# A change to a kernel

A Trainium2 kernel in Tile. Each change is traced through the code before it is run; then its result is given, and at the end why.

## The inputs

From the reference program:

~~~python
D_MODEL = 1024
BATCH = 1
SEQ = 1024
DEPTH = 2
CHUNK = 64
N_MIXERS = 3
ALPHA = (2.0 * DEPTH) ** 0.25
BETA = (8.0 * DEPTH) ** -0.25
LN_EPS = 1e-5
RMS_EPS = 1e-6
SC_WIDTH = 3
MLA_HEADS = 8
QK_NOPE = 128
QK_ROPE = 64
V_HEAD = 128
Q_LORA = 3 * D_MODEL // 8
KV_LORA = D_MODEL // 4
ROPE_THETA = 10000.0
Q_BLOCK = 128
CONF_WIDTH = 31
D_FF = 4 * D_MODEL
N_A = len(range(0, DEPTH, N_MIXERS))
N_B = len(range(1, DEPTH, N_MIXERS))
N_C = len(range(2, DEPTH, N_MIXERS))
kernel_name = "hybrid_chunk_causal_deepnorm_trunk"
_drawn_inputs = setup_inputs
def setup_inputs(seed: int = 0) -> dict:
    key = jax.random.key(seed)
    ks = iter(jax.random.split(key, 40))
    D = D_MODEL
    gain = lambda shape: 1.0 + 0.02 * jax.random.normal(next(ks), shape, jnp.float32)
    bias = lambda shape: 0.02 * jax.random.normal(next(ks), shape, jnp.float32)
    return {
        "x": jax.random.normal(next(ks), (BATCH, SEQ, D), jnp.float32),
        "sc_w_in": _normal(next(ks), (N_A, D, 3 * D), D),
        "sc_conv_w": _normal(next(ks), (N_A, SC_WIDTH, D), SC_WIDTH),
        "sc_w_out": _normal(next(ks), (N_A, D, D), D, BETA),
        "mla_w_dq": _normal(next(ks), (N_B, D, Q_LORA), D),
        "mla_g_q": gain((N_B, Q_LORA)),
        "mla_w_uq": _normal(next(ks), (N_B, Q_LORA, MLA_HEADS * (QK_NOPE + QK_ROPE)), Q_LORA),
        "mla_w_dkv": _normal(next(ks), (N_B, D, KV_LORA + QK_ROPE), D),
        "mla_g_kv": gain((N_B, KV_LORA)),
        "mla_w_uk": _normal(next(ks), (N_B, KV_LORA, MLA_HEADS, QK_NOPE), KV_LORA),
        "mla_w_uv": _normal(next(ks), (N_B, KV_LORA, MLA_HEADS, V_HEAD), KV_LORA, BETA),
        "mla_w_o": _normal(next(ks), (N_B, MLA_HEADS * V_HEAD, D), MLA_HEADS * V_HEAD, BETA),
        "cf_w_pw1": _normal(next(ks), (N_C, D, 2 * D), D),
        "cf_b_pw1": bias((N_C, 2 * D)),
        "cf_dw_w": _normal(next(ks), (N_C, CONF_WIDTH, D), CONF_WIDTH),
        "cf_dw_b": bias((N_C, D)),
        "cf_norm_g": gain((N_C, D)),
        "cf_norm_b": bias((N_C, D)),
        "cf_w_pw2": _normal(next(ks), (N_C, D, D), D, BETA),
        "cf_b_pw2": bias((N_C, D)),
        "ff_w1": _normal(next(ks), (DEPTH, D, D_FF), D, BETA),
        "ff_w2": _normal(next(ks), (DEPTH, D_FF, D), D_FF, BETA),
        "ln_mix_g": gain((DEPTH, D)),
        "ln_mix_b": bias((DEPTH, D)),
        "ln_ff_g": gain((DEPTH, D)),
        "ln_ff_b": bias((DEPTH, D)),
    }
def setup_inputs(seed=0):
    import zlib
    import numpy as np
    out = dict(_drawn_inputs(seed))
    spreads = {}
    factors = {'mla_w_dq': 3.478,
     'mla_g_q': 8.0,
     'mla_w_uq': 3.49,
     'mla_w_dkv': 2.8,
     'mla_g_kv': 8.0,
     'mla_w_uk': 3.812}
    for name, (base, spread) in spreads.items():
        noise = np.random.default_rng([zlib.crc32(name.encode()), seed]).standard_normal(out[name].shape)
        drawn = base * np.exp(spread * noise) if base else spread * noise
        out[name] = __import__('jax').numpy.asarray(drawn.astype(out[name].dtype))
    for name, factor in factors.items():
        out[name] = (out[name] * factor).astype(out[name].dtype)
    return out
~~~

## The kernel

This version passes the check below.

~~~python
import concourse.bass as bass
import concourse.tile as tile
from concourse import mybir
from concourse.masks import make_identity
from concourse._compat import with_exitstack
F32 = mybir.dt.float32
F32R = mybir.dt.float32r
AF = mybir.ActivationFunctionType
ALU = mybir.AluOpType
AX = mybir.AxisListType
P = 128
T = 1024
D = 1024
NT = T // P
NK = D // P
HB = 512
HEADS = 8
DEPTH = 2
ALPHA = (2.0 * DEPTH) ** 0.25
LN_EPS = 1e-5
RMS_EPS = 1e-6
Q_LORA = 384
KV_LORA = 256
DFF = 4096
NF = DFF // P
SCALE = (128 + 64) ** -0.5
NEG = -3.0e38
GV_LN = 0
GV_CONV = 48
GV_GQ = 72
GV_GKV = 75
GV_N = 77
@with_exitstack
def trunk_kernel(ctx, tc, x, xT, w_sci, w_sco, w_lat, w_qk, w_rv, w_o, w_f1, w_f2, gvec, grow, rope, out):
    nc = tc.nc
    sb = ctx.enter_context(tc.tile_pool(name="sb", bufs=1))
    banks = []
    nb = [8]
    def psum(name):
        return tc.tile_pool(name=name, bufs=1, space=bass.MemoryType.PSUM, reuse_waits="tile")
    dr = ctx.enter_context(tc.tile_pool(name="dr", bufs=1, space=bass.MemoryType.DRAM))
    work = []
    def stage_pool(name):
        pool = tc.tile_pool(name=name, bufs=1, reuse_waits="tile")
        work.append(pool.__enter__())
        return pool
    NACT = 34
    def act1(dtype=F32R):
        return sb.tile([P, 2 * HB], dtype, tag="act", bufs=NACT, name="act")
    def act():
        t = act1()
        return t[:, 0:HB], t[:, HB:2 * HB]
    def tmp(w=T):
        return work[-1].tile([P, w], F32, tag="tmp", bufs=4, name="tmp")
    def row(w=HB):
        return sb.tile([P, w], F32, tag="row", bufs=4, name="row")
    def stat(w=8):
        return sb.tile([P, w], F32, tag="stat", bufs=6, name="stat")
    def xrt():
        return act1(F32)
    def psA():
        return banks[-1].tile([P, T], F32, tag="pA", bufs=2, name="pA")
    def psB():
        return banks[-1].tile([P, HB], F32, tag="pB", bufs=nb[0], name="pB")
    def split(src, hi, lo):
        nc.scalar.copy(hi, src)
        nc.vector.tensor_tensor(lo, src, hi.bitcast(F32), op=ALU.subtract)
    def wpair():
        t = work[-1].tile([P, 2 * T], F32R, tag="w", bufs=5, name="w")
        return t[:, 0:T], t[:, T:2 * T]
    def hbt():
        return work[-1].tile([P, HB], F32, tag="half", bufs=14, name="half")
    def fpair():
        t = work[-1].tile([P, 2 * HB], F32R, tag="fp", bufs=8, name="fp")
        return t[:, 0:HB], t[:, HB:2 * HB]
    def piece(src, w=T):
        wh, wl = wpair()
        for a in range(0, w, HB):
            b = min(w, a + HB)
            raw = work[-1].tile([P, HB], F32, tag="raw", bufs=2, name="raw")
            nc.sync.dma_start(raw[:, 0:b - a], src[:, a:b])
            split(raw[:, 0:b - a], wh[:, a:b], wl[:, a:b])
        return wh, wl
    def mm3(ps, lhs, rhs, first, last):
        (lh, ll), (rh, rl) = lhs, rhs
        nc.tensor.matmul(ps, lh, rh, start=first, stop=False)
        nc.tensor.matmul(ps, lh, rl, start=False, stop=False)
        nc.tensor.matmul(ps, ll, rh, start=False, stop=last)
    def cols(pr, a, b):
        return pr[0][:, a:b], pr[1][:, a:b]
    ident = sb.tile([P, P], F32, name="ident")
    make_identity(nc, ident)
    ones = sb.tile([P, 1], F32, name="ones")
    nc.vector.memset(ones, 1.0)
    gv = sb.tile([P, GV_N], F32, name="gv")
    nc.gpsimd.dma_start(gv, gvec)
    eps = sb.tile([P, 1], F32, name="eps")
    nc.vector.memset(eps, LN_EPS)
    warm = stat()
    nc.scalar.activation(warm[:, 0:1], eps, AF.Sqrt)
    def proj(ps, wp, k0, nk, rhs):
        for k in range(nk):
            mm3(ps, cols(wp, k0 + k * P, k0 + (k + 1) * P), rhs[k], k == 0, k == nk - 1)
    def token_out(t, lhs, wps, xr, first):
        n = len(lhs)
        c = slice((t % 4) * P, (t % 4 + 1) * P)
        for d in range(2):
            s = slice(d * HB, (d + 1) * HB)
            ps = psB()
            for i in range(n):
                lh, ll = lhs[i]
                mm3(ps, (lh[:, c], ll[:, c]), cols(wps[i], d * HB, (d + 1) * HB), i == 0, i == n - 1)
            if first:
                nc.vector.scalar_tensor_tensor(xr[:, s], xr[:, s], ALPHA, ps, op0=ALU.mult, op1=ALU.add)
            else:
                nc.vector.tensor_tensor(xr[:, s], xr[:, s], ps, op=ALU.add)
    def newton(r, v, t):
        nc.vector.tensor_tensor(t, r, r, op=ALU.mult)
        nc.vector.tensor_tensor(t, t, v, op=ALU.mult)
        nc.vector.tensor_scalar(t, t, -0.5, 1.5, op0=ALU.mult, op1=ALU.add)
        nc.vector.tensor_tensor(r, r, t, op=ALU.mult)
    def ln_stats(xr):
        s = stat(24)
        st = s[:, 0:12].rearrange("p (a b) -> p a b", a=2)
        for d in range(2):
            nc.vector.bn_stats(st[:, d], xr[:, d * HB:(d + 1) * HB])
        mv = s[:, 12:14]
        nc.vector.bn_aggr(mv, st)
        var, r, t = mv[:, 1:2], s[:, 14:15], s[:, 15:16]
        nc.scalar.activation(t, var, AF.Sqrt, bias=eps)
        nc.vector.reciprocal(r, t)
        nc.vector.tensor_scalar(t, var, LN_EPS, r, op0=ALU.add, op1=ALU.mult)
        nc.vector.tensor_scalar(t, t, r, -0.5, op0=ALU.mult, op1=ALU.mult)
        nc.vector.tensor_scalar(r, t, 1.5, r, op0=ALU.add, op1=ALU.mult)
        return mv[:, 0:1], r, s
    def ln_z(xr):
        mu, r, _ = ln_stats(xr)
        nc.vector.tensor_scalar(xr, xr, mu, r, op0=ALU.subtract, op1=ALU.mult)
    def ln_T(l, half, k, xrs, y, cut):
        ps = psB()
        for j in range(4):
            nc.tensor.transpose(ps[:, j * P:(j + 1) * P], xrs[half * 4 + j][:, k * P:(k + 1) * P], ident)
        nc.scalar.activation(y, ps, AF.Identity, scale=gv[:, l * 16 + k:l * 16 + k + 1],
                             bias=gv[:, l * 16 + 8 + k:l * 16 + 9 + k])
        if not cut:
            return None
        h, lo = act()
        split(y, h, lo)
        return h, lo
    def ln_rows(l):
        gr = []
        for i in range(2):
            for d in range(2):
                r = row()
                nc.gpsimd.dma_start(r, grow[2 * l + i:2 * l + i + 1, d * HB:(d + 1) * HB].broadcast_to([P, HB]))
                gr.append(r)
        return gr
    def ln_affine(xr, gr, engs):
        for d in range(2):
            s = slice(d * HB, (d + 1) * HB)
            engs[d].tensor_tensor(xr[:, s], xr[:, s], gr[d], op=ALU.mult)
            engs[d].tensor_tensor(xr[:, s], xr[:, s], gr[2 + d], op=ALU.add)
    class Stage:
        def __init__(self, keep):
            self.xt = [[None] * NK, [None] * NK]
            self.keep = keep
            self.y = [None] * NK
            self.todo = []
        def pump(self, n):
            for _ in range(min(n, len(self.todo))):
                self.todo.pop(0)()
        def add_T(self, l, half, xrs, order=range(NK)):
            def mk(k):
                def f():
                    if self.keep:
                        if self.y[k] is None:
                            self.y[k] = act1(F32)
                        y = self.y[k][:, half * HB:(half + 1) * HB]
                    else:
                        y = act1(F32)[:, 0:HB]
                    self.xt[half][k] = ln_T(l, half, k, xrs, y, not (self.keep and half and k < 4))
                return f
            self.todo += [mk(k) for k in order]
    def last_chunk(l, lhs_of, wps, xrs, first, zs):
        st = Stage(True)
        for t in range(NT):
            token_out(t, lhs_of(t), wps, xrs[t], first)
            ln_z(xrs[t])
            nc.gpsimd.dma_start(zs[t * P:(t + 1) * P], xrs[t])
            if t == 3:
                st.add_T(l, 0, xrs)
            if t > 3:
                st.pump(4)
        st.add_T(l, 1, xrs, (4, 5, 6, 7, 0, 1, 2, 3))
        return st
    NPAIR = NF // 2
    LEAD = 4
    def ffn(l, lnl, st, zs, hs, out_l, finish):
        xc = {1: st.xt[0][0:4], 2: st.xt[0][4:8]}
        raw = {}
        s1w = {}
        held = {}
        def load(p):
            raw[p] = [act1(F32), act1(F32)]
            for i in range(2):
                nc.sync.dma_start(raw[p][i], w_f1[l, p + NPAIR * i])
        def sums(p):
            (a11, a12), (a21, a22) = [(r[:, 0:HB], r[:, HB:T]) for r in raw[p]]
            s1 = s1w[p] = hbt()
            nc.gpsimd.tensor_tensor(s1, a21, a22, op=ALU.add)
            nc.gpsimd.tensor_tensor(a21, a11, a21, op=ALU.subtract)
            nc.gpsimd.tensor_tensor(a11, s1, a11, op=ALU.subtract)
            nc.gpsimd.tensor_tensor(a12, a12, a11, op=ALU.subtract)
        def operand(p, k):
            r1, r2 = raw[p]
            src = {1: r1[:, 0:HB], 2: r1[:, HB:T], 3: r1[:, HB:T], 4: r2[:, HB:T], 5: s1w.get(p),
                   6: r1[:, 0:HB], 7: r2[:, 0:HB]}[k]
            wh, wl = fpair()
            split(src, wh, wl)
            return wh, wl
        def product(p, k):
            wp = operand(p, k)
            ps = psB()
            for j in range(4):
                mm3(ps, cols(wp, j * P, (j + 1) * P), xc[k][j], j == 0, j == 3)
            return ps
        def add(o, a, b, op=ALU.add):
            nc.vector.tensor_tensor(o, a, b, op=op)
        def begin(p):
            s1 = hbt()
            nc.scalar.copy(s1, product(p, 1))
            c11 = hbt()
            add(c11, s1, product(p, 2))
            held[p] = [s1, c11, None]
        def rest(p):
            s1, c11, c12 = held.pop(p)
            ps = product(p, 6)
            if c12 is None:
                u2 = hbt()
                add(u2, s1, ps)
                u3 = hbt()
                add(u3, u2, product(p, 7))
                ps = product(p, 5)
                add(u2, u2, ps)
                c22 = hbt()
                add(c22, u3, ps)
                add(u2, u2, product(p, 3))
                c12 = u2
            else:
                add(c12, c12, ps)
                u3 = s1
                add(u3, s1, ps)
                add(u3, u3, product(p, 7))
                ps = product(p, 5)
                add(c12, c12, ps)
                c22 = hbt()
                add(c22, u3, ps)
            c21 = u3
            add(c21, u3, product(p, 4), ALU.subtract)
            a11, a21, a12, a22 = c11, c12, c21, c22
            for a in (a11, a21, a22, a12):
                nc.scalar.activation(a, a, AF.Relu)
                nc.scalar.activation(a, a, AF.Square)
            s1 = hbt()
            add(s1, a21, a22)
            s2 = hbt()
            add(s2, s1, a11, ALU.subtract)
            s3 = a21
            add(s3, a11, a21, ALU.subtract)
            s4 = hbt()
            add(s4, a12, s2, ALU.subtract)
            for k, a in ((1, a11), (4, a22), (5, s1), (6, s2), (7, s3), (2, a12), (3, s4)):
                nc.gpsimd.dma_start(hs[k, p], a)
        def combine(j):
            b11, b12 = st.y[j][:, 0:HB], st.y[j][:, HB:T]
            b21, b22 = st.y[j + 4][:, 0:HB], st.y[j + 4][:, HB:T]
            for k, o, a, b in ((5, b11, b12, b11), (7, b12, b22, b12), (6, b22, b22, b11), (4, b21, b22, b21)):
                (nc.gpsimd if k == 7 else nc.vector).tensor_tensor(o, a, b, op=ALU.subtract)
                h, lo = act()
                split(o, h, lo)
                xc.setdefault(k, []).append((h, lo))
        for p in range(LEAD):
            load(p)
        for p in range(LEAD):
            begin(p)
            st.pump(2)
            sums(p)
        st.pump(len(st.todo))
        xc[3] = st.xt[1][4:8]
        for p in range(LEAD):
            held[p][2] = hbt()
            add(held[p][2], held[p][0], product(p, 3))
            combine(p)
        for p in range(LEAD):
            rest(p)
            raw.pop(p)
        for p in range(LEAD, NPAIR):
            load(p)
            begin(p)
            sums(p)
            rest(p)
            raw.pop(p)
        gr = ln_rows(lnl)
        xrs = []
        for t in range(NT):
            xr = xrt()
            nc.sync.dma_start(xr, zs[t * P:(t + 1) * P])
            ln_affine(xr, gr, (nc.gpsimd, nc.gpsimd))
            xrs.append(xr)
        ta = [act1(F32) for _ in range(NPAIR // 2)]
        tb = [act1(F32) for _ in range(NPAIR // 2)]
        st2 = Stage(False)
        def second(k, p):
            sl = slice((p % 2) * HB, (p % 2 + 1) * HB)
            a, b = ta[p // 2][:, sl], tb[p // 2][:, sl]
            r, c = {1: (0, 0), 2: (1, 0), 5: (0, 1), 6: (1, 1), 3: (1, 1), 7: (0, 1), 4: (1, 0)}[k]
            w = a if k == 1 else b if k == 3 else hbt()
            nc.sync.dma_start(w, w_f2[l, p + NPAIR * r, :, c * HB:(c + 1) * HB])
            if k == 5:
                nc.gpsimd.tensor_tensor(a, w, a, op=ALU.subtract)
                w = a
            elif k == 6:
                nc.gpsimd.tensor_tensor(a, w, a, op=ALU.subtract)
                w = a
            elif k == 7:
                nc.gpsimd.tensor_tensor(b, b, w, op=ALU.subtract)
                w = b
            elif k == 4:
                nc.gpsimd.tensor_tensor(a, a, w, op=ALU.subtract)
                w = a
            wp = fpair()
            split(w, *wp)
            return wp
        parts = {1: ((0, 0), (0, 1), (1, 0), (1, 1)), 2: ((0, 0),), 5: ((0, 1), (1, 1)),
                 6: ((0, 1), (1, 0), (1, 1)), 3: ((0, 1),), 7: ((1, 0), (1, 1)), 4: ((1, 0),)}
        for k in (1, 2, 5, 6, 3, 7, 4):
            pss = [psB() for _ in range(4)]
            for p in range(NPAIR):
                hr = hbt()
                nc.sync.dma_start(hr, hs[k, p])
                hh, hl = act()
                split(hr, hh, hl)
                wp = second(k, p)
                for j in range(4):
                    c = slice(j * P, (j + 1) * P)
                    mm3(pss[j], (hh[:, c], hl[:, c]), wp, p == 0, p == NPAIR - 1)
                if k in (7, 4) and p >= 3:
                    st2.pump(1)
            for j in range(4):
                for i, d in parts[k]:
                    o = xrs[4 * i + j][:, d * HB:(d + 1) * HB]
                    if k == 1:
                        nc.vector.scalar_tensor_tensor(o, o, ALPHA, pss[j], op0=ALU.mult, op1=ALU.add)
                    else:
                        nc.vector.tensor_tensor(o, o, pss[j], op=ALU.subtract if k == 4 else ALU.add)
                if k in (3, 4):
                    finish(4 * (k == 4) + j, xrs)
            if k in (3, 4) and out_l is not None:
                st2.add_T(out_l, int(k == 4), xrs)
        return st2, xrs
    scope = psum("p0")
    banks.append(scope.__enter__())
    stage = stage_pool("s0")
    zs = [dr.tile([T, D], F32, name="z%d" % i) for i in range(2)]
    hs = {(k, p): dr.tile([P, HB], F32, name="h%d_%d" % (k, p)) for k in range(1, 8) for p in range(NPAIR)}
    xt0 = [[None] * NK, [None] * NK]
    xraw = []
    def load_xt(half, k):
        if half == 0:
            xraw.append(act1(F32))
        r = xraw[k][:, half * HB:(half + 1) * HB]
        nc.scalar.dma_start(r, xT[k * P:(k + 1) * P, half * HB:(half + 1) * HB])
    def split_xt(half, k):
        r = xraw[k][:, half * HB:(half + 1) * HB]
        h, lo = act()
        split(r, h, lo)
        xt0[half][k] = (h, lo)
    def gate(c, half, psc, psh, psb, carry):
        cy = tmp()
        ct, y = cy[:, 0:HB], cy[:, HB:T]
        nc.scalar.copy(ct, psc)
        u = row(HB + 2)
        if half == 0:
            nc.vector.memset(u[:, 0:2], 0.0)
        else:
            nc.vector.tensor_copy(u[:, 0:2], carry[:, HB:HB + 2])
        nc.vector.tensor_tensor(u[:, 2:HB + 2], ct, psh, op=ALU.mult)
        w = lambda i: gv[:, GV_CONV + 8 * i + c:GV_CONV + 8 * i + c + 1]
        nc.vector.tensor_scalar(y, u[:, 0:HB], w(0), None, op0=ALU.mult)
        nc.vector.scalar_tensor_tensor(y, u[:, 1:HB + 1], w(1), y, op0=ALU.mult, op1=ALU.add)
        nc.vector.scalar_tensor_tensor(y, u[:, 2:HB + 2], w(2), y, op0=ALU.mult, op1=ALU.add)
        nc.vector.tensor_tensor(y, y, psb, op=ALU.mult)
        h, lo = act()
        split(y, h, lo)
        return (h, lo), u
    yt = {}
    wraw = [act1(F32) for _ in range(3)]
    wps = [wpair() for _ in range(3)]
    for q in range(4):
        sl = slice(q * 256, (q + 1) * 256)
        load_xt(0, 2 * q)
        for i, m in enumerate((8, 16, 0)):
            nc.sync.dma_start(wraw[i][:, sl], w_sci[m][:, sl])
        load_xt(0, 2 * q + 1)
        split_xt(0, 2 * q)
        for i in range(3):
            split(wraw[i][:, sl], wps[i][0][:, sl], wps[i][1][:, sl])
        split_xt(0, 2 * q + 1)
    for k in range(NK):
        load_xt(1, k)
    for k in range(NK):
        split_xt(1, k)
    carry = None
    for half in range(2):
        pss = [psB() for _ in range(3)]
        for k in range(NK):
            for i in range(3):
                mm3(pss[i], cols(wps[i], k * P, (k + 1) * P), xt0[half][k], k == 0, k == NK - 1)
        yt[0, half], carry = gate(0, half, *pss, carry)
    xrs = [xrt() for _ in range(NT)]
    for t in range(NT):
        nc.vector.tensor_copy(xrs[t][:, 0:1], carry[:, 0:1])
        nc.gpsimd.dma_start(xrs[t], x[t * P:(t + 1) * P])
    def sc_channel(c):
        wp = [piece(w_sci[m]) for m in (8 + c, 16 + c, c)]
        carry = None
        for half in range(2):
            pss = [psB() for _ in range(3)]
            for i in range(3):
                proj(pss[i], wp[i], 0, NK, xt0[half])
            yt[c, half], carry = gate(c, half, *pss, carry)
    for c in range(1, 5):
        sc_channel(c)
    wso = [piece(w_sco[i]) for i in range(4)]
    for t in range(NT):
        token_out(t, [yt[i, t // 4] for i in range(4)], wso, xrs[t], True)
    for c in range(5, 8):
        sc_channel(c)
    wso = [piece(w_sco[4 + i]) for i in range(4)]
    st = last_chunk(0, lambda t: [yt[4 + i, t // 4] for i in range(4)], wso, xrs, False, zs[0])
    stage.__exit__(None, None, None)
    stage = stage_pool("s1")
    spill = dr.tile([T, D], F32, name="spill")
    def keep_z(t, xrs):
        ln_z(xrs[t])
        nc.gpsimd.dma_start(spill[t * P:(t + 1) * P], xrs[t])
    st, xrs = ffn(0, 0, st, zs[0], hs, 1, keep_z)
    stage.__exit__(None, None, None)
    stage = stage_pool("s2")
    XT = st.xt
    lat = {}
    acc = {}
    def latent(i, half, wp):
        ps = psB()
        proj(ps, wp, 0, NK, XT[half])
        if i == 5:
            return ps
        hs = slice(half * HB, (half + 1) * HB)
        if half == 0:
            lat[i] = act1(F32)
            if i in (0, 3):
                acc[i // 3] = act1(F32)
        lat[i, half] = lat[i][:, hs]
        nc.scalar.copy(lat[i, half], ps)
        a = acc[i // 3][:, hs]
        if i in (0, 3):
            nc.scalar.activation(a, ps, AF.Square)
        else:
            sq = tmp(HB)
            nc.scalar.activation(sq, ps, AF.Square)
            nc.vector.tensor_tensor(a, a, sq, op=ALU.add)
    def rms_rstd(g, half, n):
        ps = psB()
        for j in range(4):
            c = half * HB + j * P
            nc.tensor.matmul(ps[:, j:j + 1], acc[g][:, c:c + P], ones, start=True, stop=True)
        s = stat(24)
        v, r, t = s[:, 0:4], s[:, 4:8], s[:, 8:12]
        nc.vector.tensor_scalar(v, ps[:, 0:4], 1.0 / n, RMS_EPS, op0=ALU.mult, op1=ALU.add)
        nc.scalar.activation(t, v, AF.Sqrt)
        nc.vector.reciprocal(r, t)
        newton(r, v, t)
        return r
    def rms_scale(rs, half, ids, gcol):
        r = psB()
        for j in range(4):
            nc.tensor.matmul(r[:, j * P:(j + 1) * P], rs[:, j:j + 1].broadcast_to([P, P]), ident,
                             start=True, stop=True)
        o = []
        for j, i in enumerate(ids):
            y = tmp(HB)
            nc.vector.scalar_tensor_tensor(y, lat[i, half], gv[:, gcol + j:gcol + j + 1], r,
                                           op0=ALU.mult, op1=ALU.mult)
            h, lo = act()
            split(y, h, lo)
            o.append((h, lo))
        return o
    lw = [piece(w_lat[i]) for i in range(3)]
    for i in range(3):
        latent(i, 0, lw[i])
        st.pump(4)
    for i in range(3):
        latent(i, 1, lw[i])
    ropes = []
    for i in range(2):
        for half in range(2):
            r = row()
            nc.gpsimd.dma_start(r, rope[i, :, half * HB:(half + 1) * HB])
            ropes.append(r)
    def rotate(ps, half):
        ab = tmp()
        a, b = ab[:, 0:HB], ab[:, HB:T]
        for j in range(4):
            k = j ^ 1
            nc.scalar.copy(b[j * 32:(j + 1) * 32], ps[k * 32:(k + 1) * 32])
        nc.vector.tensor_tensor(a, ropes[half], ps, op=ALU.mult)
        nc.vector.tensor_tensor(b, b, ropes[2 + half], op=ALU.mult)
        nc.vector.tensor_tensor(a, a, b, op=ALU.add)
        return a
    lw = [piece(w_lat[i]) for i in range(3, 6)]
    kpe = []
    latent(3, 0, lw[0])
    rs = [rms_rstd(0, half, Q_LORA) for half in range(2)]
    latent(3, 1, lw[0])
    cq = [rms_scale(rs[half], half, (0, 1, 2), GV_GQ) for half in range(2)]
    for half in range(2):
        latent(4, half, lw[1])
    for half in range(2):
        ps = latent(5, half, lw[2])
        if half == 0:
            rs = [rms_rstd(1, i, KV_LORA) for i in range(2)]
        h, lo = act()
        split(rotate(ps, half), h, lo)
        kpe.append((h, lo))
    ckv = [rms_scale(rs[half], half, (3, 4), GV_GKV) for half in range(2)]
    hw = {}
    qn, kn, qp, vv = {}, {}, {}, {}
    def evac(ps):
        h, lo = act()
        split(ps, h, lo)
        return h, lo
    def load_qk(h):
        hw["qk", h] = piece(w_qk[h], 640)
    def load_rv(j):
        hw["rv", j] = piece(w_rv[j], 896)
    def do_q(h, half):
        ps = psB()
        proj(ps, hw["qk", h], 0, 3, cq[half])
        qn[h, half] = evac(ps)
    def do_k(h, half):
        ps = psB()
        proj(ps, hw["qk", h], 384, 2, ckv[half])
        kn[h, half] = evac(ps)
    def do_rope(j, half):
        ps = psB()
        proj(ps, hw["rv", j], 0, 3, cq[half])
        a = rotate(ps, half)
        for e in range(2):
            s, o = slice(64 * e, 64 * e + 64), slice(64 - 64 * e, 128 - 64 * e)
            if half == 0:
                qp[2 * j + e] = act1()
            t = qp[2 * j + e][:, half * HB:(half + 1) * HB]
            nc.scalar.copy(t[s], a[s])
            nc.vector.tensor_tensor(t[o], a[s], t[s].bitcast(F32), op=ALU.subtract)
            qp[2 * j + e, half] = t
    def do_v(j, i):
        ps = psB()
        for n in range(2):
            kb = 2 * i + n
            for k in range(2):
                ch, cl = ckv[kb // 4][k]
                c = slice((kb % 4) * P, (kb % 4 + 1) * P)
                mm3(ps[:, n * 256:(n + 1) * 256], (ch[:, c], cl[:, c]),
                    cols(hw["rv", j], 384 + 256 * k, 640 + 256 * k), k == 0, k == 1)
        vv[j, i] = evac(ps)
    def proj_units(h):
        u = [lambda: load_qk(h)]
        if h % 2 == 0:
            u.append(lambda: load_rv(h // 2))
        u += [lambda half=half: do_q(h, half) for half in range(2)]
        if h % 2 == 0:
            u += [lambda half=half: do_rope(h // 2, half) for half in range(2)]
        u += [lambda half=half: do_k(h, half) for half in range(2)]
        if h % 2 == 0:
            u += [lambda i=i: do_v(h // 2, i) for i in range(4)]
        return u
    def score(h, qb):
        L = (qb + 1) * P
        ps = psB() if L <= HB else psA()
        c = slice((qb % 4) * P, (qb % 4 + 1) * P)
        qh, ql = (a[:, c] for a in qn[h, qb // 4])
        qr = qp[h, qb // 4][:, c]
        for half in range(2):
            n = min(max(L - half * HB, 0), HB)
            if n == 0:
                continue
            n = max(n, 256)
            o = ps[:, half * HB:half * HB + n]
            kh, kl = (a[:, 0:n] for a in kn[h, half])
            rh, rl = (a[:, 0:n] for a in kpe[half])
            nc.tensor.matmul(o, qh, kh, start=True, stop=False)
            nc.tensor.matmul(o, qh, kl, start=False, stop=False)
            nc.tensor.matmul(o, ql, kh, start=False, stop=False)
            nc.tensor.matmul(o, qr, rh, start=False, stop=False)
            nc.tensor.matmul(o, qr, rl, start=False, stop=True)
        nc.vector.memset(ps[0:64, L - 64:L], NEG)
        s = stat()
        nc.vector.reduce_max(s[:, 0:1], ps[:, 0:L], axis=AX.X)
        nc.vector.tensor_scalar(s[:, 1:2], s[:, 0:1], -SCALE, None, op0=ALU.mult)
        p = tmp()
        nc.scalar.activation(p[:, 0:L], ps[:, 0:L], AF.Exp, bias=s[:, 1:2], scale=SCALE, accum_out=s[:, 2:3])
        nc.vector.reciprocal(s[:, 3:4], s[:, 2:3])
        nc.vector.tensor_scalar(p[:, 0:L], p[:, 0:L], s[:, 3:4], None, op0=ALU.mult)
        return p
    pt = {}
    def transp(h, qb, p):
        g = qb // 2
        o = (qb % 2) * P
        if (h, g) not in pt:
            pt[h, g] = []
            for _ in range((2 * g + 1) // 4 + 1):
                a, b = wpair()
                pt[h, g].append((a.rearrange("p (k q) -> p k q", k=4), b.rearrange("p (k q) -> p k q", k=4)))
            kb = 2 * g + 1
            for a in pt[h, g][kb // 4]:
                nc.gpsimd.memset(a[:, kb % 4, 0:P].bitcast(F32), 0.0)
        for q4 in range(0, qb + 1, 4):
            n = min(4, qb + 1 - q4)
            ps = psB()
            for j in range(n):
                nc.tensor.transpose(ps[:, j * P:(j + 1) * P], p[:, (q4 + j) * P:(q4 + j + 1) * P], ident)
            a, b = pt[h, g][q4 // 4]
            src = ps[:, 0:n * P].rearrange("p (k q) -> p k q", k=n)
            split(src, a[:, 0:n, o:o + P], b[:, 0:n, o:o + P])
    oT = {}
    def pv(h, g):
        if h not in oT:
            oT[h] = xrt()
        ps = psB()
        n = 2 * g + 2
        e = (h % 2) * P
        for kb in range(n):
            vh, vl = vv[h // 2, kb // 2]
            c = slice((kb % 2) * 256 + e, (kb % 2) * 256 + e + P)
            a, b = pt[h, g][kb // 4]
            mm3(ps[:, 0:256], (vh[:, c], vl[:, c]), (a[:, kb % 4], b[:, kb % 4]), kb == 0, kb == n - 1)
        nc.scalar.copy(oT[h][:, g * 256:(g + 1) * 256], ps[:, 0:256])
    for f in proj_units(0):
        f()
    nxt = proj_units(1)
    for _ in range(3):
        nxt.pop(0)()
    scope.__exit__(None, None, None)
    scope = psum("p1")
    banks.append(scope.__enter__())
    nb[0] = 4
    units = [(h, qb) for h in range(HEADS) for qb in range(NT)]
    ot = {}
    wo = []
    xrs = []
    def split_o(h):
        for half in range(2):
            ot[h, half] = evac(oT[h][:, half * HB:(half + 1) * HB])
    def residual(gr):
        xr = xrt()
        t = len(xrs)
        nc.gpsimd.dma_start(xr, spill[t * P:(t + 1) * P])
        ln_affine(xr, gr, (nc.vector, nc.gpsimd))
        xrs.append(xr)
    def out_units():
        gr = ln_rows(1)
        u = [lambda h=h: split_o(h) for h in range(4)]
        u += [lambda: wo.append(piece(w_o[len(wo)])) for _ in range(4)]
        for t in range(NT):
            u.append(lambda: residual(gr))
            u.append(lambda t=t: token_out(t, [ot[i, t // 4] for i in range(4)], wo, xrs[t], True))
        return u
    ps_ = {}
    fill = []
    pend = []
    LAG = 2
    def turn(j):
        h, qb = units[j]
        transp(h, qb, ps_.pop(j))
        if qb % 2 == 1:
            pend.append((h, qb // 2))
    for i, (h, qb) in enumerate(units):
        if qb == 0:
            while fill:
                fill.pop(0)()
            fill = nxt if h == 0 else proj_units(h + 1) if h + 1 < HEADS else out_units()
        ps_[i] = score(h, qb)
        for _ in range(3):
            if fill:
                fill.pop(0)()
        while pend:
            pv(*pend.pop(0))
        if i >= LAG:
            turn(i - LAG)
    for j in range(len(units) - LAG, len(units)):
        turn(j)
        while pend:
            pv(*pend.pop(0))
    while fill:
        fill.pop(0)()
    scope.__exit__(None, None, None)
    scope = psum("p2")
    banks.append(scope.__enter__())
    nb[0] = 8
    for h in range(4, 8):
        split_o(h)
    wo = [piece(w_o[4 + i]) for i in range(4)]
    st = last_chunk(2, lambda t: [ot[4 + i, t // 4] for i in range(4)], wo, xrs, False, zs[1])
    stage.__exit__(None, None, None)
    stage = stage_pool("s3")
    ogr = []
    def emit(t, xrs):
        if not ogr:
            ogr.extend(ln_rows(3))
        gr = ogr
        xr = xrs[t]
        mu, r, s = ln_stats(xr)
        nc.vector.tensor_scalar(s[:, 17:18], mu, r, -1.0, op0=ALU.mult, op1=ALU.mult)
        for d in range(2):
            c = slice(d * HB, (d + 1) * HB)
            if t == NT - 1 or (t == NT - 2 and d == 0):
                nc.vector.scalar_tensor_tensor(xr[:, c], xr[:, c], mu, gr[d], op0=ALU.subtract, op1=ALU.mult)
                nc.vector.scalar_tensor_tensor(xr[:, c], xr[:, c], r, gr[2 + d], op0=ALU.mult, op1=ALU.add)
            else:
                nc.scalar.activation(xr[:, c], xr[:, c], AF.Identity, scale=r, bias=s[:, 17:18])
                (nc.gpsimd if d else nc.vector).tensor_tensor(xr[:, c], xr[:, c], gr[d], op=ALU.mult)
                nc.gpsimd.tensor_tensor(xr[:, c], xr[:, c], gr[2 + d], op=ALU.add)
            (nc.scalar if t == NT - 1 and d == 0 else nc.sync).dma_start(out[t * P:(t + 1) * P, c], xr[:, c])
    ffn(1, 2, st, zs[1], hs, None, emit)
    stage.__exit__(None, None, None)
    scope.__exit__(None, None, None)
def layout(inputs):
    import numpy as np
    c = np.ascontiguousarray
    g = {k: np.asarray(v) for k, v in inputs.items()}
    f = np.float32
    def ktile(w):
        kk, m = w.shape
        return c(w.reshape(kk // P, P, m).transpose(1, 0, 2).reshape(P, kk // P * m))
    def mtile(w):
        kk, m = w.shape
        return c(w.reshape(kk // P, P, m // P, P).transpose(2, 1, 0, 3).reshape(m // P, P, kk))
    x = g["x"][0]
    dkv = g["mla_w_dkv"][0]
    kpe = dkv[:, KV_LORA:]
    lat = np.concatenate([g["mla_w_dq"][0], dkv[:, :KV_LORA], kpe, kpe], 1)
    uq = g["mla_w_uq"][0].reshape(Q_LORA, HEADS, 192)
    uk, uv = g["mla_w_uk"][0], g["mla_w_uv"][0]
    w_qk = np.stack([np.concatenate([ktile(uq[:, h, :P]), ktile(uk[:, h])], 1) for h in range(HEADS)])
    w_rv = np.stack([np.concatenate([ktile(uq[:, 2 * j:2 * j + 2, P:].reshape(Q_LORA, P)),
                                     ktile(uv[:, 2 * j:2 * j + 2].reshape(KV_LORA, 2 * P))], 1)
                     for j in range(HEADS // 2)])
    lns = [g["ln_mix_g"][0], g["ln_mix_b"][0], g["ln_ff_g"][0], g["ln_ff_b"][0],
           g["ln_mix_g"][1], g["ln_mix_b"][1], g["ln_ff_g"][1], g["ln_ff_b"][1]]
    col = lambda v: v.reshape(-1, P).T
    gvec = np.concatenate([col(v) for v in lns[:6]] + [col(g["sc_conv_w"][0][i]) for i in range(3)]
                          + [col(g["mla_g_q"][0]), col(g["mla_g_kv"][0])], 1)
    inv = (10000.0 ** (-np.arange(0, 64, 2, dtype=np.float64) / 64)).astype(f)
    ang = (np.arange(T, dtype=f)[:, None] * inv[None, :]).astype(np.float64)
    cos, sin = np.cos(ang).astype(f).T, np.sin(ang).astype(f).T
    rope = np.stack([np.concatenate([cos] * 4), np.concatenate([-sin, sin, -sin, sin])])
    return {
        "in_x": c(x), "in_xT": c(x.T), "in_w_sci": mtile(g["sc_w_in"][0]),
        "in_w_sco": c(g["sc_w_out"][0].reshape(NK, P, D)), "in_w_lat": mtile(lat),
        "in_w_qk": c(w_qk), "in_w_rv": c(w_rv), "in_w_o": c(g["mla_w_o"][0].reshape(NK, P, D)),
        "in_w_f1": np.stack([mtile(w) for w in g["ff_w1"]]), "in_w_f2": c(g["ff_w2"].reshape(DEPTH, NF, P, D)),
        "in_gvec": c(gvec), "in_grow": np.stack(lns), "in_rope": c(rope),
    }
def kernel(**inputs):
    import numpy as np
    import concourse.bacc as bacc
    from concourse.bass_utils import run_bass_kernel_spmd
    nc = bacc.Bacc("TRN2", target_bir_lowering=False, num_devices=1)
    arrays = layout(inputs)
    args = [nc.dram_tensor(n, a.shape, mybir.dt.from_np(a.dtype), kind="ExternalInput").ap()
            for n, a in arrays.items()]
    args.append(nc.dram_tensor("out_0", (T, D), F32, kind="ExternalOutput").ap())
    with tile.TileContext(nc) as tc:
        trunk_kernel(tc, *args)
    r = run_bass_kernel_spmd(nc, [arrays], core_ids=[0])
    return r.results[0]["out_0"].reshape(1, T, D)
~~~

## The check

Each version is built for the chip and then run in the instruction-level simulator with its race detector on. The run must end, and the outputs must be finite and agree with the reference within bounds. A version can fail by a data race, a semaphore race, a deadlock, NaN or inf, wrong values, a read of memory that it has not written, or a refusal by the build. The simulator fills memory that was never written with NaN and refuses most reads of bytes that still belong to an earlier tile. Tile gives a tile its slot at its first write; tiles of one tag take their slots in the order in which the code first writes them, while other ready work may be reordered; a deadlock over slots is found when the kernel is built. The race detector takes semaphore waits and drains, with what follows from them, as order. Queue order serves between TensorE's matmuls and transposes, except in the row-tile case below; on another engine it does not order a compute instruction's write after an earlier compute instruction's read, whatever the distance. It also counts as data races, when nothing orders them, two engines on one PSUM bank and 32-partition quadrant, reads included; two matmuls from different row tiles of one tiling mode into one bank and quadrant; and two Pool instructions in which different Q7 cores both read or both write the same 16 partitions, the cores being counted from each operand's start partition. A wait on an engine's compute instruction covers its earlier compute instructions. Most reads of SBUF or PSUM bytes last written under another tensor's name are refused, padding included.

## Change 1, to the kernel above

~~~diff
--- before.py
+++ after.py
@@ -53,7 +53,7 @@
     def tmp(w=T):
         return work[-1].tile([P, w], F32, tag="tmp", bufs=4, name="tmp")
     def row(w=HB):
-        return sb.tile([P, w], F32, tag="row", bufs=4, name="row")
+        return work[-1].tile([P, w], F32, tag="row", bufs=4, name="row")
     def stat(w=8):
         return sb.tile([P, w], F32, tag="stat", bufs=6, name="stat")
     def xrt():
@@ -69,7 +69,7 @@
         t = work[-1].tile([P, 2 * T], F32R, tag="w", bufs=5, name="w")
         return t[:, 0:T], t[:, T:2 * T]
     def hbt():
-        return work[-1].tile([P, HB], F32, tag="half", bufs=14, name="half")
+        return work[-1].tile([P, HB], F32, tag="half", bufs=19, name="half")
     def fpair():
         t = work[-1].tile([P, 2 * HB], F32R, tag="fp", bufs=8, name="fp")
         return t[:, 0:HB], t[:, HB:2 * HB]
@@ -147,11 +147,11 @@
         h, lo = act()
         split(y, h, lo)
         return h, lo
-    def ln_rows(l):
+    def ln_rows(l, new=row):
         gr = []
         for i in range(2):
             for d in range(2):
-                r = row()
+                r = new()
                 nc.gpsimd.dma_start(r, grow[2 * l + i:2 * l + i + 1, d * HB:(d + 1) * HB].broadcast_to([P, HB]))
                 gr.append(r)
         return gr
@@ -195,6 +195,8 @@
         return st
     NPAIR = NF // 2
     LEAD = 4
+    AHEAD = 6
+    AHEAD2 = 4
     def ffn(l, lnl, st, zs, hs, out_l, finish):
         xc = {1: st.xt[0][0:4], 2: st.xt[0][4:8]}
         raw = {}
@@ -218,8 +220,23 @@
             wh, wl = fpair()
             split(src, wh, wl)
             return wh, wl
+        seq = [(p, k) for p in range(LEAD) for k in (1, 2)] + [(p, 3) for p in range(LEAD)]
+        seq += [(p, k) for p in range(LEAD) for k in (6, 7, 5, 4)]
+        seq += [(p, k) for p in range(LEAD, NPAIR) for k in (1, 2, 6, 7, 5, 3, 4)]
+        ready = {}
+        def ahead(n):
+            while seq and len(ready) < n:
+                p, k = seq.pop(0)
+                if p not in raw:
+                    load(p)
+                if k == (3 if p < LEAD else 6):
+                    sums(p)
+                ready[p, k] = operand(p, k)
+            if not seq and len(ready) < 4:
+                ahead2(4 - len(ready))
         def product(p, k):
-            wp = operand(p, k)
+            ahead(AHEAD)
+            wp = ready.pop((p, k))
             ps = psB()
             for j in range(4):
                 mm3(ps, cols(wp, j * P, (j + 1) * P), xc[k][j], j == 0, j == 3)
@@ -236,7 +253,7 @@
             s1, c11, c12 = held.pop(p)
             ps = product(p, 6)
             if c12 is None:
-                u2 = hbt()
+                u2 = s1
                 add(u2, s1, ps)
                 u3 = hbt()
                 add(u3, u2, product(p, 7))
@@ -270,7 +287,7 @@
             s4 = hbt()
             add(s4, a12, s2, ALU.subtract)
             for k, a in ((1, a11), (4, a22), (5, s1), (6, s2), (7, s3), (2, a12), (3, s4)):
-                nc.gpsimd.dma_start(hs[k, p], a)
+                nc.sync.dma_start(hs[k, p], a)
         def combine(j):
             b11, b12 = st.y[j][:, 0:HB], st.y[j][:, HB:T]
             b21, b22 = st.y[j + 4][:, 0:HB], st.y[j + 4][:, HB:T]
@@ -284,68 +301,73 @@
         for p in range(LEAD):
             begin(p)
             st.pump(2)
-            sums(p)
         st.pump(len(st.todo))
         xc[3] = st.xt[1][4:8]
         for p in range(LEAD):
             held[p][2] = hbt()
             add(held[p][2], held[p][0], product(p, 3))
             combine(p)
-        for p in range(LEAD):
+        order2 = (1, 2, 5, 6, 3, 7, 4)
+        seq2 = [(k, p) for k in order2 for p in range(NPAIR)]
+        ready2 = {}
+        ta, tb = {}, {}
+        def part(d, p):
+            if p // 2 not in d:
+                d[p // 2] = act1(F32)
+            return d[p // 2][:, (p % 2) * HB:(p % 2 + 1) * HB]
+        def second(k, p):
+            hr = hbt()
+            nc.sync.dma_start(hr, hs[k, p])
+            hh, hl = act()
+            split(hr, hh, hl)
+            r, c = {1: (0, 0), 2: (1, 0), 5: (0, 1), 6: (1, 1), 3: (1, 1), 7: (0, 1), 4: (1, 0)}[k]
+            w = part(ta, p) if k == 1 else part(tb, p) if k == 3 else hbt()
+            nc.sync.dma_start(w, w_f2[l, p + NPAIR * r, :, c * HB:(c + 1) * HB])
+            if k in (5, 6, 4):
+                t = part(ta, p)
+                i = (w, t) if k != 4 else (t, w)
+                nc.gpsimd.tensor_tensor(t, *i, op=ALU.subtract)
+                w = t
+            elif k == 7:
+                t = part(tb, p)
+                nc.gpsimd.tensor_tensor(t, t, w, op=ALU.subtract)
+                w = t
+            wp = fpair()
+            split(w, *wp)
+            return hh, hl, wp
+        def ahead2(n):
+            while seq2 and len(ready2) < n:
+                ready2[seq2[0]] = second(*seq2[0])
+                seq2.pop(0)
+        for p in range(NPAIR):
+            if p >= LEAD:
+                begin(p)
             rest(p)
-            raw.pop(p)
-        for p in range(LEAD, NPAIR):
-            load(p)
-            begin(p)
-            sums(p)
-            rest(p)
-            raw.pop(p)
-        gr = ln_rows(lnl)
         xrs = []
-        for t in range(NT):
+        def residual(t, gr):
             xr = xrt()
             nc.sync.dma_start(xr, zs[t * P:(t + 1) * P])
             ln_affine(xr, gr, (nc.gpsimd, nc.gpsimd))
             xrs.append(xr)
-        ta = [act1(F32) for _ in range(NPAIR // 2)]
-        tb = [act1(F32) for _ in range(NPAIR // 2)]
         st2 = Stage(False)
-        def second(k, p):
-            sl = slice((p % 2) * HB, (p % 2 + 1) * HB)
-            a, b = ta[p // 2][:, sl], tb[p // 2][:, sl]
-            r, c = {1: (0, 0), 2: (1, 0), 5: (0, 1), 6: (1, 1), 3: (1, 1), 7: (0, 1), 4: (1, 0)}[k]
-            w = a if k == 1 else b if k == 3 else hbt()
-            nc.sync.dma_start(w, w_f2[l, p + NPAIR * r, :, c * HB:(c + 1) * HB])
-            if k == 5:
-                nc.gpsimd.tensor_tensor(a, w, a, op=ALU.subtract)
-                w = a
-            elif k == 6:
-                nc.gpsimd.tensor_tensor(a, w, a, op=ALU.subtract)
-                w = a
-            elif k == 7:
-                nc.gpsimd.tensor_tensor(b, b, w, op=ALU.subtract)
-                w = b
-            elif k == 4:
-                nc.gpsimd.tensor_tensor(a, a, w, op=ALU.subtract)
-                w = a
-            wp = fpair()
-            split(w, *wp)
-            return wp
         parts = {1: ((0, 0), (0, 1), (1, 0), (1, 1)), 2: ((0, 0),), 5: ((0, 1), (1, 1)),
                  6: ((0, 1), (1, 0), (1, 1)), 3: ((0, 1),), 7: ((1, 0), (1, 1)), 4: ((1, 0),)}
-        for k in (1, 2, 5, 6, 3, 7, 4):
+        for k in order2:
             pss = [psB() for _ in range(4)]
             for p in range(NPAIR):
-                hr = hbt()
-                nc.sync.dma_start(hr, hs[k, p])
-                hh, hl = act()
-                split(hr, hh, hl)
-                wp = second(k, p)
+                ahead2(AHEAD2)
+                hh, hl, wp = ready2.pop((k, p))
                 for j in range(4):
                     c = slice(j * P, (j + 1) * P)
                     mm3(pss[j], (hh[:, c], hl[:, c]), wp, p == 0, p == NPAIR - 1)
+                if k == 1 and p >= 4:
+                    if p == 4:
+                        gr = ln_rows(lnl, hbt)
+                    if p < 4 + NT:
+                        residual(p - 4, gr)
                 if k in (7, 4) and p >= 3:
                     st2.pump(1)
+            ahead2(AHEAD2)
             for j in range(4):
                 for i, d in parts[k]:
                     o = xrs[4 * i + j][:, d * HB:(d + 1) * HB]
@@ -716,7 +738,7 @@
     ogr = []
     def emit(t, xrs):
         if not ogr:
-            ogr.extend(ln_rows(3))
+            ogr.extend(ln_rows(3, hbt))
         gr = ogr
         xr = xrs[t]
         mu, r, s = ln_stats(xr)
~~~

### Trace

1. The hunks, in diff order.
 - `row` moves from `sb` to the stage pool, still four slots.
 - `half` goes from 14 to 19 slots.
 - `ln_rows` takes an allocator; both `ffn` callers now pass `hbt`.
 - `AHEAD = 6`, `AHEAD2 = 4`; `seq`, `ready`, `ahead` prepare `fp` operands early and issue `load` and `sums`.
 - `u2 = s1` is updated in place.
 - The `hs` stores move from the gpsimd to the sync queue.
 - `second` also loads and splits `hr`; `ta`, `tb` become dicts filled on demand; `ahead2` runs ahead across `k`.
 - `residual` loads `xrs` inside the `k == 1` loop.
 - `emit` takes its rows from `hbt`.

2. Space, in bytes per partition.
 - `sb`: `act` 34·4096 = 139264, `stat` 6·96 = 576, `ident` 512, `gv` 320, `ones` and `eps` 32 each; total 140736.
 - s1 and s3: `half` 19·2048 = 38912, `fp` 8·4096 = 32768; total 71680. No `row` or `tmp` is drawn there.
 - The sum is 212416. The Trainium skill gives 224 KiB less a 16 KiB descriptor scratch, 212992. It fits with 576 spare.
 - s0: 16384 + 40960 + 4096 + 4·2080 = 69760, less than s1.

3. Does a `row` tile outlive its stage? `carry` is last read by `tensor_copy(xrs[t][:, 0:1], carry[:, 0:1])` and by the gates, inside s0. `ropes` and `ln_rows(1)` lie in s2. `do_rope(3)` belongs to `proj_units(6)`, drained before `out_units()` asks for four rows, so the rope slots come free. No row crosses a boundary.

4. Does `seq` match the calls? `begin` asks (p,1),(p,2) for p = 0..3, then (p,3), then `rest` asks 6, 7, 5, 4; for p ≥ 4 it is 1, 2, 6, 7, 5, 3, 4. `seq` has exactly these orders, so `ready.pop` always finds its key. At `product(0,1)`, `ahead(6)` makes (0,1),(0,2),(1,1),(1,2),(2,1),(2,2).

5. Are raw values taken before `sums` overwrites them? For p < 4, `sums(p)` runs at k == 3, after (p,1) and (p,2) split a11 and a12. For p ≥ 4 it runs at k == 6, again after both; k = 3 then reads the new a12, as in the former code. `s1w[p]` is written before operand 5. Values agree.

6. Slots of `fp`: eight, at most six ready. Operands are consumed in allocation order. In the tail, ready plus ready2 stays at four. A later operand never has to release an earlier one, so no cycle arises.

7. Slots of `act`, the tight place. Before `combine`: `xc[1..3]` 12, `y` 8, `raw` 8, that is 28. Each `combine` adds four and frees two.
 - At j = 2, `product(2,3)` has made ready (2,3),(3,3),(0,6),(0,7),(0,5),(0,4). Both tiles of raw 0 are therefore fully read: 28 + 4 − 2 = 30 live, peak 34.
 - At j = 3: 32 live. k = 5 and 7 reach 34. `y[3]` is last read by the k = 6 subtraction, before that k's split, so k = 6 stays at 34. k = 4 needs one more. `product(3,3)` has emitted (1,6), the last reader of `raw[1][0]`, which frees it. 34 suffices.
 - Do these operands need anything from `combine`? They need only raw data and `fp` slots; their matmuls come later. No cycle.

8. Slots of `half`. Entering `rest(0)`: s1, c11, c12 for four p is 12, and `s1w` for p = 1..3 is 3 (`s1w[0]` was read by operand (0,5) already). `rest(0)` adds c22, s1, s2, s4: 19 exactly. Further, operand (1,5) is emitted by `product(0,4)`, which frees another. `rest(1)` peaks at 14 and `rest(2)` at 10; later trips hold about seven plus one or two. Closed.

9. The tail, p = 15. When `seq` is empty and three are ready, `ahead2(1)` runs `second(1,0)`; at (15,4) at most three entries exist. They read `hs[1,0]` to `hs[1,2]`, stored in `rest(0..2)`. `hs[1,15]` is not read until after `rest(15)`. Does `act` block here? 28 of `xc`, at most four `hh`, two `ta` is 34, with raw 15's last readers already emitted; the products then free `xc`. `half` has room for the last four tiles.

10. Main loop order. `second(5,p)` writes `ta` as w − t after `second(1,p)` split it; k = 6 is w − t, k = 4 is t − w, k = 7 is b − w: the same arithmetic. The split copies sit in `fp`, so running four ahead across a `k` boundary overwrites only tiles whose readers are already traced, and Tile orders the write after those readers.

11. `residual` runs for p = 4..11, t = 0..7, so `xrs` has eight entries before the k = 1 additions. `gr` holds four `half` slots for that time, leaving 15; `ogr` holds four to the end, and each `second` uses two at most, released by its split or subtract. `residual` in `ffn` is a local name and does not touch the outer one. The `act` total there: `ta` 8, `tb` 8, `xrs` 8, `hh` about five, then `xt` in k = 7 while `tb` is released pairwise ahead of the pumps: near 31.

12. `u2 = s1` with p ≥ 4: s1 + product 6 goes to `u2`, `u3` reads that, and old s1 has no later reader. Correct.

13. The sync stores: the Trainium skill says DMAs on one queue are not ordered by it, so the `hs` read needs the store's semaphore. Both name the same DRAM tile, so Tile places that wait; layer 1's stores likewise wait for layer 0's reads. PSUM still uses 8 `pB` banks, each product reading its own; `pss` takes four.

14. Weighing: the space total and the exact fit of `act` and `half` are the riskiest points. The riskiest new access is the fourth split of `combine(3)`, closed by operand (1,6) from `ready[p, k] = operand(p, k)`. No fault was met; the forecast is a pass, with residual doubt on slots and the 576 spare bytes.

Verdict before the run: it passes the check (chance of passing: 79 in 100).

### Result

The version passed the check. It also gave the right result on a Trainium2 chip.

## Why change 1 passed

A near version was refused by the build:

~~~text
ValueError: Not enough space for pool "s1" with 64 kb per partition, max_allocated=0 in MemoryType.SB. There was 62.28125 kb per partition left
  Pool allocated at kernel.py:45
  line 787, in kernel: trunk_kernel(tc, *args)
~~~

From that version to this one (the hunks that bear on the fault; 4 others are left out):

~~~diff
--- before.py
+++ after.py
@@ -54,5 +54,5 @@
         return work[-1].tile([P, w], F32, tag="tmp", bufs=4, name="tmp")
     def row(w=HB):
-        return sb.tile([P, w], F32, tag="row", bufs=4, name="row")
+        return work[-1].tile([P, w], F32, tag="row", bufs=4, name="row")
     def stat(w=8):
         return sb.tile([P, w], F32, tag="stat", bufs=6, name="stat")
@@ -70,7 +70,7 @@
         return t[:, 0:T], t[:, T:2 * T]
     def hbt():
-        return work[-1].tile([P, HB], F32, tag="half", bufs=14, name="half")
+        return work[-1].tile([P, HB], F32, tag="half", bufs=19, name="half")
     def fpair():
-        t = work[-1].tile([P, 2 * HB], F32R, tag="fp", bufs=9, name="fp")
+        t = work[-1].tile([P, 2 * HB], F32R, tag="fp", bufs=8, name="fp")
         return t[:, 0:HB], t[:, HB:2 * HB]
     def piece(src, w=T):
@@ -148,9 +148,9 @@
         split(y, h, lo)
         return h, lo
-    def ln_rows(l):
+    def ln_rows(l, new=row):
         gr = []
         for i in range(2):
             for d in range(2):
-                r = row()
+                r = new()
                 nc.gpsimd.dma_start(r, grow[2 * l + i:2 * l + i + 1, d * HB:(d + 1) * HB].broadcast_to([P, HB]))
                 gr.append(r)
@@ -292,62 +308,65 @@
             add(held[p][2], held[p][0], product(p, 3))
             combine(p)
-        for p in range(LEAD):
-            if p >= 2:
-                load(p + 2)
+        order2 = (1, 2, 5, 6, 3, 7, 4)
+        seq2 = [(k, p) for k in order2 for p in range(NPAIR)]
+        ready2 = {}
+        ta, tb = {}, {}
+        def part(d, p):
+            if p // 2 not in d:
+                d[p // 2] = act1(F32)
+            return d[p // 2][:, (p % 2) * HB:(p % 2 + 1) * HB]
+        def second(k, p):
+            hr = hbt()
+            nc.sync.dma_start(hr, hs[k, p])
+            hh, hl = act()
+            split(hr, hh, hl)
+            r, c = {1: (0, 0), 2: (1, 0), 5: (0, 1), 6: (1, 1), 3: (1, 1), 7: (0, 1), 4: (1, 0)}[k]
+            w = part(ta, p) if k == 1 else part(tb, p) if k == 3 else hbt()
+            nc.sync.dma_start(w, w_f2[l, p + NPAIR * r, :, c * HB:(c + 1) * HB])
+            if k in (5, 6, 4):
+                t = part(ta, p)
+                i = (w, t) if k != 4 else (t, w)
+                nc.gpsimd.tensor_tensor(t, *i, op=ALU.subtract)
+                w = t
+            elif k == 7:
+                t = part(tb, p)
+                nc.gpsimd.tensor_tensor(t, t, w, op=ALU.subtract)
+                w = t
+            wp = fpair()
+            split(w, *wp)
+            return hh, hl, wp
+        def ahead2(n):
+            while seq2 and len(ready2) < n:
+                ready2[seq2[0]] = second(*seq2[0])
+                seq2.pop(0)
+        for p in range(NPAIR):
+            if p >= LEAD:
+                begin(p)
             rest(p)
-            raw.pop(p)
-        for p in range(LEAD, NPAIR):
-            begin(p)
-            sums(p)
-            if p + 2 < NPAIR:
-                load(p + 2)
-            rest(p)
-            raw.pop(p)
-        gr = ln_rows(lnl)
         xrs = []
-        for t in range(NT):
+        def residual(t, gr):
             xr = xrt()
             nc.sync.dma_start(xr, zs[t * P:(t + 1) * P])
             ln_affine(xr, gr, (nc.gpsimd, nc.gpsimd))
             xrs.append(xr)
-        ta = [act1(F32) for _ in range(NPAIR // 2)]
-        tb = [act1(F32) for _ in range(NPAIR // 2)]
         st2 = Stage(False)
-        def second(k, p):
-            sl = slice((p % 2) * HB, (p % 2 + 1) * HB)
-            a, b = ta[p // 2][:, sl], tb[p // 2][:, sl]
-            r, c = {1: (0, 0), 2: (1, 0), 5: (0, 1), 6: (1, 1), 3: (1, 1), 7: (0, 1), 4: (1, 0)}[k]
-            w = a if k == 1 else b if k == 3 else hbt()
-            nc.sync.dma_start(w, w_f2[l, p + NPAIR * r, :, c * HB:(c + 1) * HB])
-            if k == 5:
-                nc.gpsimd.tensor_tensor(a, w, a, op=ALU.subtract)
-                w = a
-            elif k == 6:
-                nc.gpsimd.tensor_tensor(a, w, a, op=ALU.subtract)
-                w = a
-            elif k == 7:
-                nc.gpsimd.tensor_tensor(b, b, w, op=ALU.subtract)
-                w = b
-            elif k == 4:
-                nc.gpsimd.tensor_tensor(a, a, w, op=ALU.subtract)
-                w = a
-            wp = fpair()
-            split(w, *wp)
-            return wp
         parts = {1: ((0, 0), (0, 1), (1, 0), (1, 1)), 2: ((0, 0),), 5: ((0, 1), (1, 1)),
                  6: ((0, 1), (1, 0), (1, 1)), 3: ((0, 1),), 7: ((1, 0), (1, 1)), 4: ((1, 0),)}
-        for k in (1, 2, 5, 6, 3, 7, 4):
+        for k in order2:
             pss = [psB() for _ in range(4)]
             for p in range(NPAIR):
-                hr = hbt()
-                nc.sync.dma_start(hr, hs[k, p])
-                hh, hl = act()
-                split(hr, hh, hl)
-                wp = second(k, p)
+                ahead2(AHEAD2)
+                hh, hl, wp = ready2.pop((k, p))
                 for j in range(4):
                     c = slice(j * P, (j + 1) * P)
                     mm3(pss[j], (hh[:, c], hl[:, c]), wp, p == 0, p == NPAIR - 1)
+                if k == 1 and p >= 4:
+                    if p == 4:
+                        gr = ln_rows(lnl, hbt)
+                    if p < 4 + NT:
+                        residual(p - 4, gr)
                 if k in (7, 4) and p >= 3:
                     st2.pump(1)
+            ahead2(AHEAD2)
             for j in range(4):
                 for i, d in parts[k]:
@@ -720,5 +739,5 @@
     def emit(t, xrs):
         if not ogr:
-            ogr.extend(ln_rows(3))
+            ogr.extend(ln_rows(3, hbt))
         gr = ogr
         xr = xrs[t]
~~~

The place nearest to breaking was SBUF space. The near version kept `row` in `sb`. Its stage pool `s1` needs 14·2048 for `half` plus 9·4096 for `fp`, which is 65536 bytes, the 64 kb of the message. The build left 62.28125 kb, 63776 bytes, so it was refused 1760 bytes short. The message names pool `s1` and the sizes.

The passing version needs more in `s1`: 19·2048 + 8·4096 = 71680 bytes. It fits because `row` now returns `work[-1].tile(...)`, which takes the four row slots, about 4·2080 = 8320 bytes, out of `sb`. About 72096 bytes then remain for `s1`, some 416 to spare. With `row` still in `sb`, the 71680 bytes would be 7904 over the 63776 (not run).

The saving holds only because `ffn` and `emit` take their rows from the `half` slots, `ln_rows(lnl, hbt)` and `ln_rows(3, hbt)`, so `s1` and `s3` draw no `row` tag. Stage `s0`, with rows, needs 69760 bytes and is smaller.

The rule, that open pools must fit together in one partition, comes from the message. The slot order also holds: `act` meets its limit of 34 exactly in `combine(3)`, `half` peaks at 18 of its 19 in `rest(0)`, and reads emitted by `ahead` free the raw tiles.

The trace in hindsight. The forecast was right. Step 2 decided it, by finding that `row` is in no `ffn` stage and that `s1` needs 71680 bytes.

- Step 2, "It fits with 576 spare", repeated in step 14 as "the 576 spare bytes": the near message leaves 63776 bytes beside an `sb` that differs only by `row`. With rows of 2080 bytes that gives 63776 + 8320 − 71680 = 416. The step's 212992 limit is 160 above what the message implies.

Step 7's 30 live at j = 2 and 34 at the fourth split of `combine(3)` hold. Its "peak 34" at j = 2 is one too high: `y[2]` is free before the k = 6 split there too, which gives 33.

Step 8's 12 + 3 on entering `rest(0)` holds, but "19 exactly" is one too high. Operand (1,5) is emitted by `product(0,7)`, before `c22` is written, so `s1w[1]` is already read and the peak is 18; `product(0,4)` emits (2,6). Both slips are on the safe side. The pass settles the open doubts on space and on slot deadlock.

To carry over. When a tag moves between a long-lived pool and a stage pool while slot counts grow, add every open pool in bytes for each stage, and list which tags that stage really draws; check too that no tile of the moved tag is read after its stage closes.
